# A change to a kernel

A Trainium2 kernel in raw Bass. Each change is traced through the code before it is run; then its result is given, and at the end why.

## The inputs

From the reference program:

~~~python
D_MODEL = 1024
BATCH = 1
SEQ = 512
DEPTH = 1
GRID_W = 64
CTX_LEN = 256
H_RET = 4
RET_DK = 128
RET_DV = 128
RET_W = H_RET * RET_DV
H_GDN = 4
GDN_DK = 128
GDN_DV = 128
GDN_W = H_GDN * GDN_DV
SHORT_CONV = 3
CHUNK = 128
ROPE_BASE = 10000.0
N_STATE = 2 * RET_W + 2 * GDN_W + 4 * H_GDN
N_QUERY = 2 * RET_W + 2 * GDN_W + 2 * D_MODEL
N_IN = N_STATE + N_QUERY
N_EXPERTS = 64
TOP_K = 8
N_GROUPS = 8
TOPK_GROUPS = 4
D_EXPERT = 256
D_SHARED = 256
ROUTED_SCALE = 2.5
EXPERT_BLOCK = 128
EPS = 1e-6
D_MIX = D_MODEL
CONV_CH = D_MIX // 2
CONV_WIDTH = 31
N_HEADS = 8
HEAD_DIM = (D_MIX - CONV_CH) // N_HEADS
ATTN_W = N_HEADS * HEAD_DIM
NA_ROWS = 8
NA_COLS = 16
QB_W = 16
KB_W = 32
N_EXPERTS_2 = 16
D_EXPERT_2 = 2048
EC_FACTOR = 2
N_MOD = 6
NEG_INF = -1e30
W_IN_COLS = 2 * CONV_CH + 3 * ATTN_W
_drawn_inputs = setup_inputs
def setup_inputs(seed=0):
    out = dict(first_inputs(seed))
    for name, value in second_inputs(seed + 1).items():
        if name != "x":
            out[name + "_2"] = value
    return out
def setup_inputs(seed=0):
    import zlib
    import numpy as np
    out = dict(_drawn_inputs(seed))
    spreads = {}
    factors = {'norm_mix_post': 3.65,
     'norm_ffn_post': 5.486,
     'ret_gn_w': 4.362,
     'gdn_norm_w': 4.1,
     'ctx_2': 3.268,
     'b_mod_2': 4.5,
     'norm_mix_g_2': 8.0,
     'conv_b_2': 8.0,
     'conv_ln_g_2': 8.0,
     'conv_ln_b_2': 8.0,
     'rpb_2': 8.0,
     'norm_ffn_g_2': 8.0}
    for name, (base, spread) in spreads.items():
        noise = np.random.default_rng([zlib.crc32(name.encode()), seed]).standard_normal(out[name].shape)
        drawn = base * np.exp(spread * noise) if base else spread * noise
        out[name] = jnp.asarray(drawn.astype(out[name].dtype))
    for name, factor in factors.items():
        out[name] = (out[name] * factor).astype(out[name].dtype)
    return out
~~~

## The kernel

This version passes the check below. Parts that the changes do not touch are left out, as marked.

~~~python
from contextlib import ExitStack
import concourse.bass as bass
import numpy as np
from concourse import mybir
ALU = mybir.AluOpType
ACT = mybir.ActivationFunctionType
F32 = mybir.dt.float32
I32 = mybir.dt.int32
U32 = mybir.dt.uint32
AX = mybir.AxisListType.X
EPS = 1e-6
NX, NC = 4, 2
# ... lines 13 to 54 left out
    cols, at = {}, 0
# ... lines 56 to 61 left out
class Signal:
    def __init__(self, sem, unit):
        self.sem, self.unit, self.n, self.table, self.total = sem, unit, 0, {}, None
    def up(self, *step):
        self.n += self.unit
        assert self.total is None or self.n <= self.table[step], (step, self.n)
        if self.total is None:
            self.table[step] = self.n
        return self.sem, self.unit
    def at(self, *step):
        return self.sem, self.table[step] if self.total is not None else 0
# ... lines 73 to 76 left out
class Signals:
    def __init__(self, nc, ctx):
        self.nc, self.ctx, self.by = nc, ctx, {}
    def __call__(self, name, unit=1):
        if name not in self.by:
            self.by[name] = Signal(self.ctx.enter_context(self.nc.semaphore(name)), unit)
        return self.by[name]
    def dma(self, name):
        return self(name, 16)
# ... lines 86 to 91 left out
class Area:
    def __init__(self, arena, lo, hi):
        self.arena, self.at, self.hi = arena, lo, hi
# ... lines 95 to 107 left out
class Kernel:
    W = 53100
    def __init__(self, nc, ctx, I, out):
        self.nc, self.I, self.out = nc, I, out
        self.S = Signals(nc, ctx)
        self.arena = ctx.enter_context(nc.sbuf_tensor("arena", [128, self.W], F32))
        self.ps = [ctx.enter_context(nc.psum_tensor(f"b{i}", [128, 512], F32)) for i in range(8)]
        cst = Area(self.arena, 0, self.W)
        self.CT = cst(NCONST)
        self.C = {k: self.CT[:, a:a + n] for k, (a, n) in CCOLS.items()}
        self.ident = self.C["ident"]
        self.C["iota64"] = self.C["iota"][:, 0:64]
        self.X0 = cst.at
        self.X = cst(4096).rearrange("p (t d) -> p t d", t=4)
        self.R0 = cst.at
        self.G1, self.A2, self.S2, self.G2 = cst(1024), cst(1024), cst(1024), cst(1024)
        self.msb = cst(1536).rearrange("p (b n) -> p b n", b=3)
        self.small, self.small_at = cst(1024), 0
        self.base1 = cst.at
        ar = self.area(self.base1)
# ... lines 128 to 133 stand in the diff
        self.modd = dram("modd", [128, 3, 512], F32)
# ... lines 135 to 138 left out
    def area(self, lo, hi=None):
        return Area(self.arena, lo, hi or self.W)
    def tiny(self, n):
        self.small_at += n
        assert self.small_at <= 1024
        return self.small[:, self.small_at - n:self.small_at]
class Norm:
    def __init__(self, K, name, tiles, bufs, trash, ssc, dstT, banks, shared=True):
        self.shared = shared
        self.K, self.name, self.tiles, self.bufs, self.trash = K, name, tiles, bufs, trash
        self.ssc, self.dstT, self.banks = ssc, dstT, banks
        S = K.S
        self.mm, self.dve, self.act, self.pool = S("norm_mm"), S("norm_dve"), S("norm_act"), S("norm_pool")
    def bank(self, i, half):
# ... lines 153 to 158 left out
        e.activation(r, r, ACT.Sqrt, bias=self.K.eps, scale=1.0 / 1024).then_inc(*self.act.up(n, "rms", i))
    def scale(self, e, i):
        n, nb, r = self.name, len(self.bufs), self.ssc[:, i:i + 1]
        src, A, _, _ = self.tiles[i]
# ... lines 163 to 171 left out
        e.tensor_tensor(b, b, self.tiles[i][2], ALU.add).then_inc(*(self.pool if self.shared else self.dve).up(n, "row", i))
    def row(self, e, i):
        e.wait_ge(*(self.pool if self.shared else self.dve).at(self.name, "row", i))
    def transpose(self, e, i):
        n, nb, N = self.name, len(self.bufs), len(self.banks)
        self.row(e, i)
        for half in range(2):
            before = 2 * i + half - N
# ... lines 180 to 221 left out
    def done(self, e):
        self.out(e, len(self.tiles) - 1)
class Rows:
    def __init__(self, K, name, rows, gains, banks):
        self.K, self.name, self.rows, self.gains, self.banks = K, name, rows, gains, banks
        S = K.S
        self.mm, self.dve, self.act = S("rows_mm"), S("rows_dve"), S("rows_act")
    def spread(self, e, n):
        N = len(self.banks)
        _, j, sel, _, _ = self.rows[n]
# ... lines 232 to 240 left out
    def take_act(self, e, n):
        dst, _, _, gain, _ = self.rows[n]
# ... lines 243 to 247 left out
    def take_dve(self, e, n):
        dst, _, _, gain, plus = self.rows[n]
# ... lines 250 to 256 left out
    def done(self, e):
        for n, row in enumerate(self.rows):
            last = all((r[3] is None) != (row[3] is None) for r in self.rows[n + 1:])
            if last:
                e.wait_ge(*(self.act if row[3] is None else self.dve).at(self.name, n, 1))
def first_rows(K):
    S, C, I, ps, msb = K.S, K.C, K.I, K.ps, K.msb
    ar = K.area(K.keep1)
    A1x, S1x, A1c, S1c = ar(1024), ar(1024), ar(1024), ar(1024)
    cx = ar(2048).rearrange("p (t d) -> p t d", t=2)
    gains = ar(1024).rearrange("p (n d) -> p n d", n=1)
    ring = [ar(6144) for _ in range(3)]
    ss = K.tiny(6)
    piece = lambda k: ring[k // 3][:, (k % 3) * 2048:(k % 3 + 1) * 2048]
    came_w = [S.dma(f"modw{k}") for k in range(8)]
    came_c, came_c2, came_b, came_const = S.dma("cvec"), S.dma("cvec2"), S.dma("modb"), S.dma("consts")
    came_gain, came_x, came_cx = S.dma("gains"), S.dma("x"), S.dma("cx")
    mm, dve, act_ = S("first_mm"), S("first_dve"), S("first_act")
    rows = Rows(K, "first", [(S1c, 0, "selc", None, 0.0), (A1c, 1, "selc", 0, 1.0),
                             (S1x, 0, "selx", None, 0.0), (A1x, 1, "selx", 0, 1.0)], gains, range(3, 8))
# ... lines 277 to 283 stand in the diff
        e.dma_start(msb[:, 0, :], I["bmod"][:, 0, :]).then_inc(*came_b.up("first"))
        for k in range(0, 8, 2):
            e.dma_start(piece(k), I["w_mod"][0, k]).then_inc(*came_w[k].up())
        e.dma_start(K.CT, I["consts"]).then_inc(*came_const.up())
        e.dma_start(cx, I["ctx"].rearrange("(t p) d -> p t d", p=128)).then_inc(*came_cx.up("first"))
    def act(e):
        for k in range(1, 8, 2):
            e.dma_start(piece(k), I["w_mod"][0, k]).then_inc(*came_w[k].up())
# ... lines 292 to 294 left out
        e.activation(K.scT[0], K.scT[0], ACT.Silu).then_inc(*act_.up("silu", 0))
        e.wait_ge(*came_c2.at())
        e.activation(K.scT[1], K.scT[1], ACT.Silu).then_inc(*act_.up("silu", 1))
# ... lines 298 to 305 left out
                e.wait_ge(*came_cx.at("first"))
# ... lines 307 to 312 stand in the diff
            r = slice(32 * g, 32 * g + 2)
            e.tensor_tensor(msb[r, 0, :], ps[0][r, :], msb[r, 0, :], ALU.add).then_inc(*dve.up("row", g))
# ... lines 315 to 322 left out
    def pe(e):
        e.wait_ge(*act_.at("silu", 0))
        for k in range(8):
            e.wait_ge(*came_w[k].at())
            quarters = piece(k).rearrange("p (f g y) -> p g f y", f=2, g=4)
            for g in range(4):
                x = e.matmul(ps[0][32 * g:32 * g + 2, :].rearrange("p (f y) -> p f y", f=2), K.scT[0][:, k, :],
                             quarters[:, g], start=(k == 0), stop=(k == 7), skip_group_check=True)
        x.then_inc(*mm.up("rows"))
        e.wait_ge(*came_const.at())
        e.wait_ge(*dve.at("row", 3))
        for n in range(4):
            rows.spread(e, n)
        rows.done(e)
        norm.transposes(e)
    return pe, dve_, act, pool, sp
def projections(K):
    S, C, I, ps, HT = K.S, K.C, K.I, K.ps, K.HT
    ar = K.area(K.keep1)
    K.FM = FM = ar(12 * 772).rearrange("p (b n) -> p b n", b=12)
    K.RK = RK = ar(3072).rearrange("p (t n) -> p t n", t=6)
    K.RV = RV = ar(3072).rearrange("p (t n) -> p t n", t=6)
    K.RQ = RQ = ar(2048).rearrange("p (t n) -> p t n", t=4)
    GABf = ar(96)
    K.GAB = GABf.rearrange("p (t n) -> p t n", t=6)
    K.keep2 = ar.at
    ar(128)
    cw = ar(36).rearrange("p (b n) -> p b n", b=12)
    wr = [ar(4096).rearrange("p (k n) -> p k n", k=8) for _ in range(2)]
# ... lines 352 to 357 stand in the diff
    came_ab, came_cw, came_lg = S.dma("wab"), S.dma("convw"), S.dma("decays")
    mm, dve, act_, pool_ = S("proj_mm"), S("proj_dve"), S("proj_act"), S("proj_pool")
    K.proj_act, K.proj_dve, K.proj_pool, K.came_lg = act_, dve, pool_, came_lg
    SC = 128.0 ** -0.5
    groups = []
# ... lines 363 to 377 stand in the diff
        e.wait_ge(*K.first_mm.at("rows"))
        e.dma_start(wab, I["w_ab"]).then_inc(*came_ab.up())
        e.dma_start(cw, I["convw"]).then_inc(*came_cw.up())
        e.dma_start(lgs, I["small"]).then_inc(*came_lg.up())
        for ci in range(1, 7):
# ... lines 383 to 396 stand in the diff
                for t in range(6):
                    x = e.matmul(p[:, t * 16:(t + 1) * 16], abT[:, hs(t)], C["pick"], start=True, stop=True)
                x.then_inc(*mm.up(i))
                continue
            for k in range(8):
                if kind == "abT":
                    _, lo, n = where
                    r = slice(32 * (k % 4), 32 * (k % 4) + 32)
                    x = e.matmul(p[r, 0:n], wab[:, k, :], HT[:, k, lo:lo + n], start=(k < 4), stop=(k >= 4), skip_group_check=True)
                elif kind in "gvq":
                    f, lo, n = where
                    x = e.matmul(p[:, 0:n], w[:, k, hs(f)], HT[:, k, lo:lo + n], start=(k == 0), stop=(k == 7))
                else:
                    x = e.matmul(p[:, :], HT[:, k, hs(where)], w[:, k, :], start=(k == 0), stop=(k == 7))
            x.then_inc(*mm.up(i))
    def width(i):
        kind, where = groups[i][0], groups[i][3]
# ... lines 414 to 421 left out
    def act(e):
        K.norm1.done(e)
        for i, g in enumerate(groups):
            if g[1] == 4 and i == of(4)[0]:
                for b in range(12):
                    n = 772 if b < 8 else 514
                    e.wait_ge(*dve.at("conv", b))
                    e.activation(FM[:, b, 1:n - 1], cv[b % 2][:, 1:n - 1], ACT.Silu).then_inc(*act_.up("silu", b))
            if g[4] == "A":
# ... lines 431 to 443 stand in the diff
            mid = tmp[:, 1:n - 1]
            if b >= 2:
                e.wait_ge(*act_.at("silu", b - 2))
# ... lines 447 to 450 left out
            e.wait_ge(*dve.at("tap", b, 1))
            e.scalar_tensor_tensor(out=mid, in0=src[:, 2:n], scalar=cw[:, b, 2:3], in1=mid,
# ... lines 453 to 463 stand in the diff
    K.rope_q = Rope(K, "q", RQ)
    return pe, dve_, act, pool, sp
class Rope:
    def __init__(self, K, name, M):
        C, S = K.C, K.S
        self.name, self.v, self.g = name, S("rope_dve"), S("rope_pool")
        self.cos = C["cos"].rearrange("p (t o d) -> p t o d", t=4, o=1).broadcast_to([128, 4, 4, 64])
        self.sin = C["sin"].rearrange("p (t o d) -> p t o d", t=4, o=1).broadcast_to([128, 4, 4, 64])
        self.u = [K.arena[:, K.X0 + k * 1024:K.X0 + (k + 1) * 1024].rearrange("p (t h d) -> p t h d", t=4, h=4) for k in range(3)]
        h4 = M[:, 0:4, :].rearrange("p t (h z d) -> p t h z d", h=4, z=2)
        self.t1, self.t2 = h4[:, :, :, 0, :], h4[:, :, :, 1, :]
    def dve(self, e):
# ... lines 476 to 481 left out
        e.tensor_tensor(self.t2, self.t2, u[0], ALU.add).then_inc(*v.up(n, "done"))
    def pool(self, e):
        n, g, u = self.name, self.g, self.u
# ... lines 485 to 540 stand in the diff
    ar(128), ar(36)
    K.KT = KT = ar(3072).rearrange("p (h n) -> p h n", h=4)
    K.QT = QT = ar(2048).rearrange("p (h n) -> p h n", h=4)
    K.KM = KM = ar(3072).rearrange("p (t n) -> p t n", t=6)
    K.VM = VM = ar(3072).rearrange("p (t n) -> p t n", t=6)
    K.keep3 = ar.at
    GQ = K.arena[:, K.R0:K.R0 + 2048].rearrange("p (t n) -> p t n", t=4)
# ... lines 548 to 550 left out
    mm, dve, act_, pool_ = S("heads_mm"), S("heads_dve"), S("heads_act"), S("heads_pool")
    K.heads_mm, K.heads_dve, K.heads_act, K.heads_pool = mm, dve, act_, pool_
    col = lambda t: 1 + 128 * t if t < 4 else 515 + 128 * (t - 4)
    groups = [("v", t) for t in range(6)] + [("k", t) for t in range(6)] + [("q", t) for t in range(4)]
    groups += [("rq", t) for t in range(4)]
    groups += [("kt", t) for t in range(6)] + [("qt", t) for t in range(4)]
    dst = {"v": VM, "k": KM, "q": GQ}
    dstT = {"kt": KT, "qt": QT}
    N_TM = 16
# ... lines 560 to 566 stand in the diff
                e.wait_ge(*by(i - 7).at("out", i - 7))
            if (kind, t) == ("kt", 0):
                e.wait_ge(*dve.at("l2", "k"))
            if (kind, t) == ("qt", 0):
                e.wait_ge(*dve.at("l2", "q"))
            p = ps[i % 7]
            if kind == "rq":
                if t == 0:
                    e.wait_ge(*K.came_wrq.at(6))
                for k in range(8):
                    x = e.matmul(p[:, :], K.HT[:, k, hs(t)], K.wrq[:, k, :], start=(k == 0), stop=(k == 7))
                x.then_inc(*mm.up(i))
                continue
            for h in range(4):
                if kind in "vkq":
                    src = FM[:, "kvq".index(kind) * 4 + h, col(t):col(t) + 128]
                else:
                    src = (KM if kind == "kt" else GQ)[:, t, hs(h)]
                x = e.transpose(p[:, hs(h)], src, K.ident)
            x.then_inc(*mm.up(i))
    def target(i):
        kind, t = groups[i]
        if kind == "rq":
            return K.RQ[:, t, :], ps[i % 7][:, :]
        if kind in dst:
# ... lines 592 to 608 left out
        e.tensor_reduce(r, sqs[:, 0:n * 128].rearrange("p (a d) -> p a d", d=128), AX, ALU.add).then_inc(*dve.up("sum", name))
# ... lines 610 to 632 left out
        for name, M, tiles, last in (("k", KM, 6, 11), ("q", GQ, 4, 15)):
# ... lines 634 to 643 left out
    def sp(e):
        pass
    return pe, dve_, act, pool, sp
def all_of(e, *signals):
    for s in signals:
        e.wait_ge(*s.end())
def retention(K):
    S, C, ps = K.S, K.C, K.ps
    RK, RV, RQ, FM, GAB = K.RK, K.RV, K.RQ, K.FM, K.GAB
# ... lines 653 to 660 left out
    ar = K.area(K.keep3)
    QS = [ar(512), ar(512)]
    K.keep4 = ar.at
    ra = K.area(K.R0, K.R0 + 4096)
    K.RO = RO = ra(2048).rearrange("p (t n) -> p t n", t=4)
    K.GO = ra(2048).rearrange("p (t n) -> p t n", t=4)
    tmpd = heads(QS[0])
    RKT = FM[:, 4:8, :].rearrange("p b n -> p (b n)")[:, 0:3072].rearrange("p (h n) -> p h n", h=4)
    RQT = FM[:, 8:11, :].rearrange("p b n -> p (b n)")[:, 0:2048].rearrange("p (h n) -> p h n", h=4)
    K.LA = LA = K.tiny(48).rearrange("p (t n) -> p t n", t=6)
    K.BE = BE = K.tiny(48).rearrange("p (t n) -> p t n", t=6)
# ... lines 672 to 674 left out
    mm, dve, act_, pool_ = S("ret_mm"), S("ret_dve"), S("ret_act"), S("ret_pool")
    K.ret = (mm, dve, act_, pool_)
    orders = ((4, 5, 0, 1, 2, 3), (5, 4, 3, 2, 1, 0))
    T = [("kt", t) for t in range(6)] + [("qt", t) for t in range(4)]
    groups = T + [("scan", s, d) for s in range(5) for d in range(2)]
    groups += [("sc", 0), ("sc", 1), ("o", 0), ("sc", 2), ("o", 1), ("sc", 3), ("o", 2), ("o", 3)]
    bank = {g: ps[i % 7] for i, g in enumerate(groups)}
# ... lines 682 to 725 left out
    def act(e):
# ... lines 727 to 736 left out
        for i, g in enumerate(T):
            if i % 2 == 0:
                e.wait_ge(*mm.at(*g))
                dst = (RKT if g[0] == "kt" else RQT)[:, :, g[1] * 128:g[1] * 128 + 128]
# ... lines 741 to 750 left out
    def dve_(e):
# ... lines 752 to 755 left out
        e.tensor_tensor(DT, DT, per_col(C["up"], 4), ALU.mult).then_inc(*dve.up("dt", 0))
        e.tensor_tensor(tmpd, tmpd, per_col(C["lo"], 4), ALU.mult).then_inc(*dve.up("dt", 1))
        e.wait_ge(*dve.now())
        e.tensor_tensor(DT, DT, tmpd, ALU.add).then_inc(*dve.up("dt", 2))
        for i, g in enumerate(T):
            if i % 2 == 1:
                e.wait_ge(*mm.at(*g))
                dst = (RKT if g[0] == "kt" else RQT)[:, :, g[1] * 128:g[1] * 128 + 128]
                e.tensor_copy(dst, heads(bank[g][:, :])).then_inc(*dve.up("out", g))
        e.wait_ge(*act_.at("cd"))
        for s in range(5):
# ... lines 767 to 771 left out
            for d in range(2):
                p, dst = bank["scan", s, d], state(s, d)
# ... lines 774 to 785 left out
        e.tensor_scalar(w2, w1, 2.0, None, ALU.add).then_inc(*dve.up("sp", 0))
# ... lines 787 to 789 left out
        e.tensor_tensor(w1, w1, w2, ALU.mult).then_inc(*dve.up("sp", 2))
        e.wait_ge(*dve.now())
        e.tensor_tensor(w2, w1, w1, ALU.mult).then_inc(*dve.up("sp", 3))
        e.wait_ge(*dve.now())
        e.tensor_scalar(w3, w2, 1.0 / 19, 1.0 / 17, ALU.mult, ALU.add).then_inc(*dve.up("sp", 4))
# ... lines 795 to 800 left out
        e.scalar_tensor_tensor(out=w3, in0=w3, scalar=2.0, in1=w1, op0=ALU.mult, op1=ALU.mult).then_inc(*dve.up("sp", 5))
        e.wait_ge(*dve.now())
        e.scalar_tensor_tensor(out=LA, in0=LA, scalar=0.0, in1=w3, op0=ALU.max, op1=ALU.add).then_inc(*dve.up("sp", 6))
# ... lines 804 to 822 left out
    def sp(e):
        pass
    return pe, dve_, act, pool, sp
def delta_rule(K):
    S, C, ps = K.S, K.C, K.ps
    KT, QT, KM, VM, LA, BE, GO = K.KT, K.QT, K.KM, K.VM, K.LA, K.BE, K.GO
    gw = K.area(K.keep1, K.keep2)
    gl = K.area(K.X0, K.X0 + 4096)
    S_ = [gl(512), gl(512)]
    sets = [{n: gw(512) for n in ("A", "AA", "XX", "bv", "kt", "ET", "EG")} for _ in range(3)]
    for x in sets:
        x["BT"], x["off"] = gw(256), gw(256)
# ... lines 835 to 845 stand in the diff
            units.append((s, d, ((4, 5, 0, 1, 2, 3) if d == 0 else (5, 4, 3, 2, 1, 0))[s]))
    LAG, PHASES = 6, 18
    ticks = LAG * 11 + PHASES
    first = {}
    for n, (s, d, t) in enumerate(units):
# ... lines 851 to 861 left out
    def large_uses(n, ph):
# ... lines 863 to 871 left out
        if ph == 16:
            return ["V"]
        if ph == 17:
# ... lines 875 to 882 stand in the diff
            e.wait_ge(*dve.at(n, "rest"))
# ... lines 884 to 888 left out
    def free(e, n, u):
        if (n, u) in before:
            evacuated(e, before[n, u])
        return bank[n, u]
# ... lines 893 to 898 left out
    def pe(e):
        all_of(e, *K.ret)
        for tick in range(ticks):
            for n, ph in under_way(tick):
                for u in small_uses(n, ph):
                    pe_small(e, n, u)
# ... lines 905 to 912 stand in the diff
        X, XT, P, BT = B["XX"][:, 0:256], B["XX"][:, 256:512], B["A"][:, 0:256], B["BT"]
        kind, lv = u
        p = free(e, n, u)
# ... lines 916 to 994 left out
        for tick in range(ticks):
# ... lines 996 to 1012 left out
    def act_large(e, n, ph):
# ... lines 1014 to 1026 left out
        elif ph == 2:
            p = heads(bank[n, "T"][:, :])
            e.wait_ge(*dve.at(n, "K"))
            for b in range(2):
                e.activation(h64(B["AA"][half(b), 0:256]), heads(B["A"])[half(b), :, half(b)], ACT.Copy).then_inc(*act_.up(n, "blocks", b))
# ... lines 1032 to 1035 left out
        elif ph == 17 and t < 4 and first[t] == n:
            e.wait_ge(*mm.at(n, "O"))
            e.activation(GO[:, t, :], bank[n, "O"][:, :], ACT.Copy).then_inc(*act_.up(n, "O"))
    def dve_(e):
        all_of(e, *K.ret)
        for d in range(2):
            e.memset(XTF[d], 0.0).then_inc(*dve.up("clear", d))
        for tick in range(ticks):
            for n, ph in under_way(tick):
# ... lines 1045 to 1052 stand in the diff
        XX = B["XX"]
        if ph == 3:
# ... lines 1055 to 1057 left out
            e.tensor_tensor(XX.rearrange("p (u h n) -> p u h n", u=2, h=4), B["AA"].rearrange("p (u h n) -> p u h n", u=2, h=4), pair,
                            ALU.mult).then_inc(*dve.up(n, "X0"))
# ... lines 1060 to 1062 left out
        elif 4 <= ph < 12 and ph % 2:
            u = ("XX", (ph - 3) // 2)
            e.wait_ge(*mm.at(n, u))
            e.tensor_tensor(XX, XX, bank[n, u][:, :], ALU.subtract).then_inc(*dve.up(n, u))
# ... lines 1067 to 1092 left out
            e.tensor_scalar(B["A"], B["ET"], 0.0, None, ALU.max).then_inc(*dve.up(n, "A"))
# ... lines 1094 to 1101 left out
                e.scalar_tensor_tensor(out=B["A"][:, hs(h)], in0=bank[n, "K"][:, hs(h)], scalar=be[:, h:h + 1], in1=B["A"][:, hs(h)],
                                       op0=ALU.mult, op1=ALU.mult).then_inc(*dve.up(n, "K"))
# ... lines 1104 to 1125 left out
                    e.tensor_copy(S_[d], p[:, :]).then_inc(*dve.up(n, "S"))
# ... lines 1127 to 1130 left out
                    e.tensor_tensor(S_[d], S_[d], p[:, :], ALU.add).then_inc(*dve.up(n, "S"))
    def pool(e):
        all_of(e, *K.ret)
        for tick in range(ticks):
# ... lines 1135 to 1157 left out
    def pool_large(e, n, ph):
        s, d, t = units[n]
        B = sets[n % 3]
        inclT, stri = ("up", "slo") if d == 0 else ("lo", "sup")
        if ph == 0:
            e.wait_ge(*act_.at(n, "A"))
            e.tensor_tensor(heads(B["A"]), heads(B["A"]), per_col(C[stri], 4), ALU.mult).then_inc(*pool_.up(n, "A"))
        elif ph == 1 and t < 4:
# ... lines 1166 to 1175 stand in the diff
    RO, GO = K.RO, K.GO
    ar = K.area(K.keep1)
    RYT = heads(ar(2048))
    GYT = heads(ar(2048))
    RG = ar(2048).rearrange("p (t n) -> p t n", t=4)
    GZ = ar(2048).rearrange("p (t n) -> p t n", t=4)
    GT = ar(8192).rearrange("p (t n) -> p t n", t=4)
    gw2 = ar(1024)
# ... lines 1184 to 1195 stand in the diff
    K.ssm = ssm = K.tiny(12)
    RO3 = RO.rearrange("p t (h d) -> p (t h) d", h=4)
    GO3 = GO.rearrange("p t (h d) -> p (t h) d", h=4)
    q1 = K.arena[:, K.X0:K.X0 + 2048].rearrange("p (a d) -> p a d", a=16)
    q2 = K.arena[:, K.X0 + 2048:K.X0 + 4096].rearrange("p (a d) -> p a d", a=16)
    MT = K.area(K.keep1)(4096).rearrange("p (k n) -> p k n", k=8)
# ... lines 1202 to 1204 left out
    mm, dve, act_, pool_ = S("out_mm"), S("out_dve"), S("out_act"), S("out_pool")
    K.mix = (mm, dve, act_, pool_)
    K.came_rows = came_rows
    chunks = [I["w_in"][c] for c in range(6, 12)] + [I["w_ro"], I["w_go"], I["w_o"][0], I["w_o"][1]]
    gains = GT[:, :, 1024:2048]
    rows = Rows(K, "out", [(K.G1, 2, "selx", 1, 0.0), (K.S2, 3, "selx", None, 0.0), (K.A2, 4, "selx", 2, 1.0),
                           (K.G2, 5, "selx", 3, 0.0)], gains, range(3, 8))
    rows2 = Rows(K, "block2", [(S1c, 0, "selc", None, 0.0), (A1c, 1, "selc", 0, 1.0), (K.S1x, 0, "selx", None, 0.0),
                               (K.A1x, 1, "selx", 0, 1.0)], gw2.rearrange("p (n d) -> p n d", n=1), range(4, 8))
    norm_c = Norm(K, "mix2c", [(cx[:, i, :], A1c, S1c, i * 128) for i in range(2)], cbufs, RGf[:, 0:1024],
                  ss2[:, 4:6], HTc, range(4))
    norm = Norm(K, "ffn1", [(X[:, t, :], K.A2, K.S2, t * 128) for t in range(4)],
                [GZf[:, 0:1024], GZf[:, 1024:2048], RGf[:, 1024:2048], RGf[:, 0:1024]], RGf[:, 0:1024],
                ssm[:, 4:8], K.H2T, (0, 1, 2, 3, 6, 7, 4, 5))
    K.norm2, K.rows_first2 = norm, rows2
# ... lines 1220 to 1225 stand in the diff
    bank = {g: ps[i % 8] for i, g in enumerate(groups)}
# ... lines 1227 to 1232 stand in the diff
            e.wait_ge(*dve.at(*g))
        else:
# ... lines 1235 to 1241 stand in the diff
                e.wait_ge(*mm.at("go", 3, 1))
# ... lines 1243 to 1252 stand in the diff
        e.wait_ge(*pool_.at("gy", 1))
# ... lines 1254 to 1260 stand in the diff
                e.wait_ge(*mm.at("wo", 3, 0))
                e.dma_start(wr[2], I["w_in_2"][4]).then_inc(*came_w[2].up("v"))
            e.wait_ge(*norm.pool.at("ffn1", "row", t))
# ... lines 1264 to 1270 stand in the diff
            p = bank[g]
            if g[0] == "gate":
                _, n, t = g
                if t == 0:
                    e.wait_ge(*came_w[n % 3].at(n))
# ... lines 1276 to 1281 stand in the diff
                else:
# ... lines 1283 to 1361 left out
    def act(e):
        all_of(e, *K.gdn)
        for n in range(6):
            for t in range(4):
                e.wait_ge(*mm.at("gate", n, t))
                dst = (RG, GZ)[n][:, t, :] if n < 2 else GT[:, t, (n - 2) * 512:(n - 1) * 512]
# ... lines 1368 to 1372 left out
        for kind, dst in (("ryt", RYT), ("gyt", GYT)):
# ... lines 1374 to 1416 left out
    def take(e, kind, i):
        e.wait_ge(*mm.at(kind, i))
        if kind == "k":
            e.activation(KFc[:, i, :], ps[(4, 5, 0, 1)[i]][:, 0:256], ACT.Copy).then_inc(*act_.up(kind, i))
        else:
            e.activation(VTc[:, i, :], ps[2 + i][:, :], ACT.Copy).then_inc(*act_.up(kind, i))
    def dve_(e):
# ... lines 1424 to 1432 left out
        e.tensor_reduce(r2, q1, AX, ALU.add).then_inc(*dve.up("sum"))
        e.wait_ge(*pool_.at("sq"))
        e.tensor_reduce(r3, q2, AX, ALU.add).then_inc(*dve.up("sums"))
# ... lines 1436 to 1442 left out
        e.tensor_tensor(RO, RO, per_col(gw2[:, 0:512], 4), ALU.mult).then_inc(*dve.up("ry", 1))
# ... lines 1444 to 1449 stand in the diff
                e.tensor_copy(dst[:, :, hs(t)], heads(bank[kind, t][:, :])).then_inc(*dve.up(kind, t))
        e.wait_ge(*act_.at("gate", 5, 3))
        for t in range(4):
            for c in range(2):
                for kind, at in (("ro", 0), ("go", 1024)):
                    cs = slice(at + c * 512, at + (c + 1) * 512)
                    e.wait_ge(*mm.at(kind, t, c))
                    e.tensor_tensor(GT[:, t, cs], GT[:, t, cs], bank[kind, t, c][:, :], ALU.mult).then_inc(*dve.up(kind, t, c))
# ... lines 1458 to 1461 left out
        for t in range(4):
            e.wait_ge(*mm.at("mt", t, 1))
            e.tensor_copy(MT[:, 4:8, hs(t)], heads(bank["mt", t, 1][:, :])).then_inc(*dve.up("mt", t, 1))
# ... lines 1465 to 1513 left out
MID = 48
MORE = 56
def experts(K):
    S, C, I, ps = K.S, K.C, K.I, K.ps
# ... lines 1518 to 1520 left out
    ar = K.area(K.keep1)
    ar(4096)
    GUB, DNB = [], []
    for _ in range(3):
        GUB.append(ar(4096).rearrange("p (k n) -> p k n", k=8))
        DNB.append(ar(2048).rearrange("p (k n) -> p k n", k=2))
    K.after_ring = ar.at
# ... lines 1528 to 1532 left out
    rows = K.area(K.R0, K.R0 + 3072)
# ... lines 1534 to 1559 left out
    mm, dve, act_, pool_ = S("moe_mm"), S("moe_dve"), S("moe_act"), S("moe_pool")
# ... lines 1561 to 1567 left out
    blocks = [(w, b) for w, r in enumerate(ranks, 1) for b in ((r, 64 + r) if r < RANKS2 else (r,))]
# ... lines 1569 to 1582 left out
    def load(e, w):
        n, r = number[w], place_of(w)
        if w:
            ex = 0 if isinstance(e, Count) else e.value_load(ERK.bitcast(I32)[0:1, ranks[w - 1]:ranks[w - 1] + 1], min_val=0, max_val=63)
        if n >= 3:
            freed(e, n, "gu")
        e.dma_start(GUB[r], I["w_gu"][bass.ds(ex, 1)][0] if w else I["w_gus"]).then_inc(*came_gu[r].up(w))
        if n >= 3:
            freed(e, n, "dn")
        e.dma_start(DNB[r], I["w_dn"][bass.ds(ex, 1)][0] if w else I["w_dns"]).then_inc(*came_dn[r].up(w))
# ... lines 1593 to 2087 left out
    def sp(e):
        all_of(e, *K.moe)
        for t in range(4):
            for i, Y in enumerate((YA, YB, YC)):
                e.dma_start(Y[t], tile[i][t]).then_inc(*came_y[3 * t + i].up("y", t))
    def begin(e):
        e.wait_ge(*came_y[0].at("y", 0))
    def pe(e):
        begin(e)
# ... lines 2097 to 2173 left out
    def sp(e):
        for ci in range(5):
            if ci == 2:
                norm.done(e)
                e.wait_ge(*K.comb.at("x", 3))
            if ci >= 3:
                e.wait_ge(*mm.at(number["sg" if ci == 3 else "v", 3]))
            e.dma_start(wr[place[ci]], I["w_in_2"][chunk[ci]]).then_inc(*came_w[place[ci]].up(ci))
            if ci == 2:
                e.dma_start(cw, I["convw_2"]).then_inc(*came_cw.up())
                e.dma_start(lnr, I["lnr_2"]).then_inc(*K.came_ln.up())
                e.dma_start(gain, I["gains_2"][:, 1, :]).then_inc(*came_gain.up("second"))
# ... lines 2186 to 2279 left out
    def sp(e):
        all_of(e, *K.proj2)
        for c in range(5):
            if c == 4:
                e.wait_ge(*mm.at("values", 2, 5))
                for i in range(2):
                    e.dma_start(wo[i], I["w_out_2"][i]).then_inc(*came_wo[i].up())
                continue
            if c >= 2:
                e.wait_ge(*dve.at("bias", 4 * (c - 2) + 3, 1))
            for h in (2 * c, 2 * c + 1):
                e.dma_start(RPB[h % 4], I["rpb_2"][h]).then_inc(*came_r[h % 4].up(h))
# ... lines 2292 to 2317 left out
    def pe(e):
        all_of(e, *K.proj2)
        for n in range(20):
            if n < 16:
                scores(e, n)
            if 1 <= n <= 16:
                spread(e, n - 1)
            if n >= 5 and n % 4 != 0:
                values(e, (n - 5) // 4, ((0, 1), (2, 3), (4, 5))[n % 4 - 1])
            if n == 0:
                for t in range(4):
                    if t >= 2:
                        e.wait_ge(*act_.at("ym", t - 2))
                    for b in range(4):
                        x = e.transpose(ps[6 + t % 2][:, hs(b)], CY[:, b, hs(t)], K.ident)
                    x.then_inc(*mm.up("ym", t))
# ... lines 2334 to 2547 left out
def experts2(K):
# ... lines 2549 to 2568 left out
    NR = len(slots)
# ... lines 2570 to 2932 left out
~~~

## The check

Each version is built for the chip and then run in the instruction-level simulator with its race detector on. The run must end, and the outputs must be finite and agree with the reference within bounds. A version can fail by a data race, a semaphore race, a deadlock, NaN or inf, wrong values, a read of memory that it has not written, or a refusal by the build. The simulator fills memory that was never written with NaN and refuses most reads of bytes that still belong to an earlier tile. The race detector takes semaphore waits and drains, with what follows from them, as order. Queue order serves between TensorE's matmuls and transposes, except in the row-tile case below; on another engine it does not order a compute instruction's write after an earlier compute instruction's read, whatever the distance. It also counts as data races, when nothing orders them, two engines on one PSUM bank and 32-partition quadrant, reads included; two matmuls from different row tiles of one tiling mode into one bank and quadrant; and two Pool instructions in which different Q7 cores both read or both write the same 16 partitions, the cores being counted from each operand's start partition. A wait on an engine's compute instruction covers its earlier compute instructions. Most reads of SBUF or PSUM bytes last written under another tensor's name are refused, padding included.

## Change 1, to the kernel above

~~~diff
--- before.py
+++ after.py
@@ -128,6 +128,7 @@
         self.HT = ar(8 * 768).rearrange("p (k n) -> p k n", k=8)
         self.keep1 = ar.at
         self.eps = self.tiny(1)
+        self.which = self.tiny(4)
         self.scT = [self.tiny(16).rearrange("p (k n) -> p k n", k=8) for _ in range(2)]
         dram = lambda name, shape, t: nc.dram_tensor(name, shape, t).ap()
         self.yd = [dram(f"yd{i}", [1024, 512], F32) for i in range(3)]
@@ -277,7 +278,7 @@
     hb = [ring[0][:, i * 1024:(i + 1) * 1024] for i in range(3)]
     norm = Norm(K, "mix1", [(K.X[:, i, :], A1x, S1x, i * 128) if i < 4 else (cx[:, i - 4, :], A1c, S1c, i * 128)
                             for i in range(6)], hb, ring[1][:, 0:1024], ss, K.HT, range(8), shared=False)
-    K.norm1, K.first_mm = norm, mm
+    K.norm1, K.first_mm, K.first_act, K.first_dve = norm, mm, act_, dve
     def sp(e):
         e.dma_start(K.scT[0], I["cT"]).then_inc(*came_c.up())
         e.dma_start(K.scT[1], I["cT_2"]).then_inc(*came_c2.up())
@@ -307,6 +308,8 @@
         norm.run_act(e, ready)
     def dve_(e):
         e.memset(K.eps, EPS).then_inc(*dve.up("eps"))
+        for i, v in enumerate((1.0, 0.0, 0.0, 1.0)):
+            e.memset(K.which[:, i:i + 1], v).then_inc(*dve.up("which", i))
         e.wait_ge(*came_b.at("first"))
         e.wait_ge(*mm.at("rows"))
         for g in range(4):
@@ -352,6 +355,14 @@
     cv = [ar(772), ar(772)]
     wab = ar(256).rearrange("p (k n) -> p k n", k=8)
     abT = cv[0]
+    free = K.area(ar.at)
+    ring = [free(2048), free(2048), K.arena[:, K.X0:K.X0 + 2048]]
+    sums = [K.arena[:, K.R0:K.R0 + 2048], K.arena[:, K.R0 + 2048:K.R0 + 4096], K.arena[:, K.X0 + 2048:K.X0 + 4096]]
+    mres = K.arena[:, K.W - 512:K.W]
+    assert free.at <= K.W - 512
+    mods = ModSums(K, "mods", [(I["w_mod"], I["bmod"], K.scT[0], 1, 1, K.msb[:, 1, :]), (I["w_mod"], I["bmod"], K.scT[0], 2, 1, K.msb[:, 2, :]),
+                               (I["w_mod_2"], I["bmod_2"], K.scT[1], 0, 2, mres)], ring, [sums[0:1], sums[1:2], sums[0::2]])
+    K.mods = mods
     lgs = K.tiny(24)
     K.lg, K.alog, K.dtb = lgs[:, 0:8], lgs[:, 8:16], lgs[:, 16:24]
     came_w = [S.dma("win0"), S.dma("win1")]
@@ -363,15 +374,21 @@
     for ci, (kind, b0) in enumerate((("g", 0), ("v", 4), ("q", 8)), 1):
         for f in range(4):
             for lo, n, at in ((0, 512, 1), (512, 256, 515))[:1 if kind == "q" else 2]:
-                groups.append((kind, ci, FM[:, b0 + f, at:at + n], (f, lo, n), "A" if len(groups) % 2 == 0 else "V"))
+                if (kind, f, lo) in (("v", 2, 0), ("q", 2, 0)):
+                    groups.append(("mod", 7, None, int(kind == "q"), "M"))
+                groups.append((kind, ci, FM[:, b0 + f, at:at + n], (f, lo, n), "A" if (f + lo // 512) % 2 == 0 else "V"))
             if (kind, f) == ("v", 0):
                 groups.append(("ab", 0, GABf, None, "V"))
         if ci == 1:
             groups += [("abT", 0, abT[:, lo:lo + n], (0, lo, n), by) for lo, n, by in ((0, 512, "A"), (512, 256, "V"))]
     for ci, (kind, M, tiles) in enumerate((("rk", RK, 6), ("rv", RV, 6)), 4):
         groups += [(kind, ci, M[:, t, :], t, "A") for t in range(tiles)]
+        if kind == "rv":
+            groups.insert(len(groups) - 2, ("mod", 7, None, 2, "M"))
     of = lambda ci: [i for i, g in enumerate(groups) if g[1] == ci]
     by = lambda i: act_ if groups[i][4] == "A" else dve
+    vs = [i for i, g in enumerate(groups) if g[4] == "V"]
+    turns = {i: range(mods.N * n // len(vs), mods.N * (n + 1) // len(vs)) for n, i in enumerate(vs)}
     parts = [i for i, g in enumerate(groups) if g[0] == "abT"]
     chunk = {1: 2, 2: 3, 3: 5, 4: 0, 5: 1, 6: 4}
     def sp(e):
@@ -383,14 +400,29 @@
             if ci > 2:
                 e.wait_ge(*mm.at(of(ci - 2)[-1]))
             e.dma_start(wr[ci % 2], I["w_in"][chunk[ci]].rearrange("p (k n) -> p k n", k=8)).then_inc(*came_w[ci % 2].up(ci))
+            if ci == 2:
+                for j in range(3):
+                    mods.bias(e, j)
+            if 2 <= ci <= 4:
+                for n in range(8 * (ci - 2), 8 * (ci - 1)):
+                    if n == 2:
+                        K.norm1.done(e)
+                    mods.load(e, n)
+        mods.store(e, 2)
     def pe(e):
         K.norm1.done(e)
         for i, (kind, ci, dst, where, _) in enumerate(groups):
-            if i == of(ci)[0]:
+            if i == of(ci)[0] and kind != "mod":
                 e.wait_ge(*(came_w[ci % 2].at(ci) if ci else came_ab.at()))
             if i >= 8:
-                e.wait_ge(*by(i - 8).at("out", i - 8))
+                if groups[i - 8][0] == "mod":
+                    e.wait_ge(*mods.dve.at(mods.name, "row", groups[i - 8][3], 3))
+                else:
+                    e.wait_ge(*by(i - 8).at("out", i - 8))
             p, w = ps[i % 8], wr[ci % 2]
+            if kind == "mod":
+                mods.row(e, where, p)
+                continue
             if kind == "ab":
                 for j in parts:
                     e.wait_ge(*by(j).at("out", j))
@@ -431,13 +463,18 @@
                 take_act(e, i)
     def dve_(e):
         K.norm1.done(e)
-        for i, g in enumerate(groups):
-            if g[1] < 4 and g[4] == "V":
+        e.wait_ge(*K.first_act.at("silu", 1))
+        for i in range(of(4)[0]):
+            if groups[i][0] == "mod":
+                mods.take(e, groups[i][3], ps[i % 8])
+            if i in turns:
                 take_dve(e, i)
+                for n in turns[i]:
+                    mods.add(e, n)
         e.wait_ge(*came_cw.at())
         e.wait_ge(*pool_.at("pad", 3))
-        e.wait_ge(*act_.at("out", of(3)[-1] if groups[of(3)[-1]][4] == "A" else of(3)[-2]))
-        e.wait_ge(*dve.at("out", of(3)[-1] if groups[of(3)[-1]][4] == "V" else of(3)[-2]))
+        e.wait_ge(*act_.at("out", [i for i in of(3) if groups[i][4] == "A"][-1]))
+        e.wait_ge(*dve.at("out", vs[-1]))
         for b in range(12):
             n = 772 if b < 8 else 514
             src, tmp = FM[:, b, 0:n], cv[b % 2]
@@ -453,11 +490,15 @@
                                    op0=ALU.mult, op1=ALU.add).then_inc(*dve.up("conv", b))
         e.wait_ge(*act_.at("out", of(4)[-1]))
         K.rope_k.dve(e)
+        for i, g in enumerate(groups):
+            if g[0] == "mod" and g[3] == 2:
+                mods.take(e, 2, ps[i % 8])
     def pool(e):
         K.norm1.done(e)
         for n, c in enumerate((0, 513, 514, 771)):
             e.memset(FM[:, :, c:c + 1], 0.0).then_inc(*pool_.up("pad", n))
         e.wait_ge(*act_.at("out", of(4)[-1]))
+        e.wait_ge(*mods.dve.at(mods.name, "sum", mods.N - 1, 1))
         K.rope_k.pool(e)
     K.wrq, K.came_wrq = wr[0], came_w[0]
     K.rope_k = Rope(K, "k", RK)
@@ -485,56 +526,61 @@
         e.tensor_tensor(u[1], self.t2, self.sin, ALU.mult).then_inc(*g.up(n, "t2s"))
         e.wait_ge(*g.at(n, "t2s"))
         e.tensor_tensor(self.t2, self.t2, self.cos, ALU.mult).then_inc(*g.up(n, "t2c"))
-class ModRows:
-    def __init__(self, K, mring, mres):
-        S, I = K.S, K.I
-        self.K, self.mring = K, mring
-        blocks = [(I["w_mod"], I["bmod"], 0, b, K.msb[:, b, :]) for b in (1, 2)]
-        blocks += [(I["w_mod_2"], I["bmod_2"], 1, b, mres) for b in range(3)]
-        self.blocks = blocks
-        self.pieces = [(j, hf, k) for j in range(5) for hf in range(2) for k in range(8)]
-        self.came = [S.dma("modp0"), S.dma("modp1")]
-        self.came_b, self.out = S.dma("modbias"), S.dma("modout")
-        self.mm, self.dve = S("modrow_mm"), S("modrow_dve")
+class ModSums:
+    def __init__(self, K, name, jobs, ring, accs):
+        S = K.S
+        self.K, self.name, self.jobs, self.ring, self.accs = K, name, jobs, ring, accs
+        self.came = [S.dma(f"modw{i}") for i in range(len(ring))]
+        self.came_b = [S.dma(f"modw{4 + j}") for j in range(len(jobs))]
+        self.out = S.dma("modw7")
+        self.mm, self.dve = S("modsum_mm"), S("modsum_dve")
+        self.N = 8 * len(jobs)
+    def bias(self, e, j):
+        _, bm, _, b, _, dst = self.jobs[j]
+        e.dma_start(dst, bm[:, b, :]).then_inc(*self.came_b[j].up(self.name))
     def load(self, e, n):
-        if n < len(self.pieces):
-            j, hf, k = self.pieces[n]
-            w, _, _, b, _ = self.blocks[j]
-            if n >= 2:
-                e.wait_ge(*self.mm.at(n - 2))
-            e.dma_start(self.mring[n % 2], w[b, k, :, hf * 1024:(hf + 1) * 1024]).then_inc(*self.came[n % 2].up(n))
-    def sp(self, e, n):
-        j = n // 16
-        _, bm, _, b, dst = self.blocks[j]
-        if n == 0:
-            self.load(e, 0)
-            self.load(e, 1)
-        if n % 16 == 0:
-            if j > 2:
-                e.wait_ge(*self.out.at(j - 1))
-            e.dma_start(dst, bm[:, b, :]).then_inc(*self.came_b.up(j))
-        self.load(e, n + 2)
-        if n % 16 == 15 and j >= 2:
-            e.wait_ge(*self.dve.at(j, 3))
-            e.dma_start(self.K.modd[:, b, :], dst).then_inc(*self.out.up(j))
-    def pe(self, e, n):
-        j, hf, k = self.pieces[n]
-        e.wait_ge(*self.came[n % 2].at(n))
-        if n % 16 == 0 and n:
-            e.wait_ge(*self.dve.at(j - 1, 3))
+        R = len(self.ring)
+        w, _, _, b, _, _ = self.jobs[n // 8]
+        if n >= R:
+            e.wait_ge(*self.dve.at(self.name, "sum", n - R, self.jobs[(n - R) // 8][4] - 1))
+        e.dma_start(self.ring[n % R], w[b, n % 8]).then_inc(*self.came[n % R].up(self.name, n))
+    def add(self, e, n):
+        j, k = n // 8, n % 8
+        _, _, scT, _, conds, _ = self.jobs[j]
+        piece = self.ring[n % len(self.ring)]
+        e.wait_ge(*self.came[n % len(self.ring)].at(self.name, n))
+        for i in range(conds):
+            acc, c = self.accs[j][i], scT[:, k, i:i + 1]
+            if k == 0:
+                if j >= 2 and self.accs[j - 2][0] is acc:
+                    e.wait_ge(*self.mm.at(self.name, "row", j - 2))
+                    e.wait_ge(*self.dve.at(self.name, "sum", 8 * j - 9, 0))
+                x = e.tensor_scalar(acc, piece, c, None, ALU.mult)
+            else:
+                e.wait_ge(*self.dve.at(self.name, "sum", n - 1, i))
+                x = e.scalar_tensor_tensor(out=acc, in0=piece, scalar=c, in1=acc, op0=ALU.mult, op1=ALU.add)
+            x.then_inc(*self.dve.up(self.name, "sum", n, i))
+    def row(self, e, j, p):
+        conds = self.jobs[j][4]
+        e.wait_ge(*self.dve.at(self.name, "sum", 8 * j + 7, conds - 1))
         for g in range(4):
-            x = e.matmul(self.K.ps[7][32 * g:32 * g + 2, hf * 256:(hf + 1) * 256], self.K.scT[self.blocks[j][2]][:, k, :],
-                         self.mring[n % 2][:, g * 256:(g + 1) * 256], start=(k == 0), stop=(k == 7), skip_group_check=True)
-        x.then_inc(*self.mm.up(n))
-    def take(self, e, n):
-        if n % 16 == 15:
-            j = n // 16
-            d = self.blocks[j][4]
-            e.wait_ge(*self.mm.at(n))
-            e.wait_ge(*self.came_b.at(j))
-            for g in range(4):
-                r = slice(32 * g, 32 * g + 2)
-                e.tensor_tensor(d[r, :], self.K.ps[7][r, :], d[r, :], ALU.add).then_inc(*self.dve.up(j, g))
+            for i in range(conds):
+                lhsT = self.K.C["ones"][:, 0:2] if conds == 1 else self.K.which[:, 2 * i:2 * i + 2]
+                x = e.matmul(p[32 * g:32 * g + 2, :].rearrange("p (f y) -> p f y", f=2), lhsT,
+                             self.accs[j][i].rearrange("p (f g y) -> p g f y", f=2, g=4)[:, g],
+                             start=(i == 0), stop=(i == conds - 1), skip_group_check=True)
+        x.then_inc(*self.mm.up(self.name, "row", j))
+    def take(self, e, j, p):
+        d = self.jobs[j][5]
+        e.wait_ge(*self.mm.at(self.name, "row", j))
+        e.wait_ge(*self.came_b[j].at(self.name))
+        for g in range(4):
+            r = slice(32 * g, 32 * g + 2)
+            e.tensor_tensor(d[r, :], p[r, :], d[r, :], ALU.add).then_inc(*self.dve.up(self.name, "row", j, g))
+    def store(self, e, j):
+        _, _, _, b, _, d = self.jobs[j]
+        e.wait_ge(*self.dve.at(self.name, "row", j, 3))
+        e.dma_start(self.K.modd[:, b, :], d).then_inc(*self.out.up(self.name, j))
 def by_heads(K):
     S, FM, ps = K.S, K.FM, K.ps
     ar = K.area(K.keep2)
@@ -560,7 +606,7 @@
     on_act = lambda i: i % 2 == 0 or groups[i][0] == "rq"
     by = lambda i: act_ if on_act(i) else dve
     def pe(e):
-        for s in (K.proj_dve, K.proj_act, K.proj_pool):
+        for s in (K.proj_dve, K.proj_act, K.proj_pool, K.mods.dve):
             e.wait_ge(*s.end())
         for i, (kind, t) in enumerate(groups):
             if i >= 7:
@@ -835,11 +881,8 @@
         x["vn"], x["qe"] = gl(512), gl(512)
         x["g"], x["eg"], x["neg"] = K.tiny(4), K.tiny(4), K.tiny(8)
     XTF = [gw(512), gw(512)]
-    mring = [K.arena[:, K.keep4:K.keep4 + 1024], K.arena[:, K.keep4 + 1024:K.keep4 + 2048]]
-    rows = ModRows(K, mring, gw(512))
     mm, dve, act_, pool_ = S("gdn_mm"), S("gdn_dve"), S("gdn_act"), S("gdn_pool")
     K.gdn = (mm, dve, act_, pool_)
-    K.modrows = rows
     units = []
     for s in range(6):
         for d in range(2):
@@ -875,8 +918,8 @@
             return (["O"] if t < 4 else []) + (["S"] if s < 5 else [])
         return []
     order = [(n, u) for tick in range(ticks) for uses in (small_uses, large_uses) for n, ph in under_way(tick) for u in uses(n, ph)]
-    bank = {x: ps[i % 7] for i, x in enumerate(order)}
-    before = {x: order[i - 7] for i, x in enumerate(order) if i >= 7}
+    bank = {x: ps[i % 8] for i, x in enumerate(order)}
+    before = {x: order[i - 8] for i, x in enumerate(order) if i >= 8}
     def evacuated(e, x):
         n, u = x
         if u == "G":
@@ -905,8 +948,6 @@
             for n, ph in under_way(tick):
                 for u in large_uses(n, ph):
                     pe_large(e, n, u)
-            if tick < len(rows.pieces):
-                rows.pe(e, tick)
     def pe_small(e, n, u):
         s, d, t = units[n]
         B = sets[n % 3]
@@ -1045,8 +1086,6 @@
                 dve_small(e, n, ph)
             for n, ph in under_way(tick):
                 dve_large(e, n, ph)
-            if tick < len(rows.pieces):
-                rows.take(e, tick)
     def dve_small(e, n, ph):
         s, d, t = units[n]
         B = sets[n % 3]
@@ -1166,10 +1205,7 @@
             e.wait_ge(*act_.at(n, "ET"))
             e.tensor_tensor(heads(B["ET"]), heads(B["ET"]), per_col(C[inclT], 4), ALU.mult).then_inc(*pool_.up(n, "ET"))
     def sp(e):
-        all_of(e, *K.ret)
-        for tick in range(ticks):
-            if tick < len(rows.pieces):
-                rows.sp(e, tick)
+        pass
     return pe, dve_, act, pool, sp
 def mixer_out(K):
     S, C, I, ps, HT, X = K.S, K.C, K.I, K.ps, K.HT, K.X
@@ -1184,12 +1220,16 @@
     wr = [ar(4096) for _ in range(3)]
     cx = ar(2048).rearrange("p (t d) -> p t d", t=2)
     A1c, S1c = GT[:, 2, 1024:2048], GT[:, 3, 1024:2048]
+    mres = [ar(512), ar(512)]
     GZf, RGf = GZ.rearrange("p t n -> p (t n)"), RG.rearrange("p t n -> p (t n)")
     RYf, GYf = RYT.rearrange("p h n -> p (h n)"), GYT.rearrange("p h n -> p (h n)")
     K.KFc = KFc = RYf[:, 0:1024].rearrange("p (b n) -> p b n", b=4)
     K.VTc = VTc = RYf[:, 1024:2048].rearrange("p (t n) -> p t n", t=2)
     K.A1x, K.S1x = GYf[:, 0:1024], GYf[:, 1024:2048]
     cbufs = [GT[:, i, 1024:2048] for i in range(2)]
+    mods = ModSums(K, "more", [(I["w_mod_2"], I["bmod_2"], K.scT[1], 1 + j, 1, mres[j]) for j in range(2)],
+                   [GYf, K.arena[:, K.X0:K.X0 + 2048], K.arena[:, K.X0 + 2048:K.X0 + 4096]],
+                   [[RYf], [cx.rearrange("p t d -> p (t d)")]])
     K.ss2 = ss2 = K.tiny(20)
     K.H2T = K.area(K.base1)(4096).rearrange("p (k n) -> p k n", k=8)
     r1, r2, r3 = K.tiny(16), K.tiny(16), K.tiny(16)
@@ -1220,6 +1260,7 @@
     came_cx, came_gain2, K.came_h2 = S.dma("cx2"), S.dma("gains2"), S.dma("h2rows")
     kept = K.came_h2
     groups = [("gate", n, t) for n in range(6) for t in range(4)]
+    groups[20:20] = [("mod", j) for j in range(2)]
     groups += [("ryt", t) for t in range(4)] + [("gyt", t) for t in range(4)]
     groups += [(k, t, c) for t in range(4) for c in range(2) for k in ("ro", "go")]
     groups += [("mt", t, h) for t in range(4) for h in range(2)]
@@ -1227,6 +1268,8 @@
     def evacuated(e, g):
         if g[0] == "gate":
             e.wait_ge(*act_.at(*g))
+        elif g[0] == "mod":
+            e.wait_ge(*mods.dve.at(mods.name, "row", g[1], 3))
         elif g[0] in ("ryt", "gyt"):
             e.wait_ge(*(act_ if g[1] % 2 == 0 else dve).at(*g))
         elif g[0] in ("ro", "go"):
@@ -1235,7 +1278,6 @@
             e.wait_ge(*(dve if g[2] else act_).at(*g))
     def sp(e):
         all_of(e, *K.gdn)
-        all_of(e, K.modrows.mm, K.modrows.dve)
         e.dma_start(gw2, I["gnw"]).then_inc(*came_gnw.up())
         for n in range(10):
             if n == 9:
@@ -1243,10 +1285,27 @@
             elif n >= 3:
                 e.wait_ge(*mm.at("gate", n - 3, 3))
             e.dma_start(wr[n % 3], chunks[n]).then_inc(*came_w[n % 3].up(n))
+            if n == 2:
+                mods.bias(e, 0)
+                mods.bias(e, 1)
+                mods.load(e, 0)
+                e.wait_ge(*dve.at("sums"))
+                mods.load(e, 1)
+                mods.load(e, 2)
+            if n == 3:
+                for q in range(3, 10):
+                    mods.load(e, q)
             if n == 4:
-                e.wait_ge(*dve.at("sums"))
+                for q in range(10, 16):
+                    mods.load(e, q)
+            if n == 6:
+                e.wait_ge(*mods.dve.at(mods.name, "sum", 15, 0))
                 e.dma_start(X, I["x"].rearrange("(t p) d -> p t d", p=128)).then_inc(*came_x.up("again"))
+            if n == 7:
+                e.wait_ge(*mods.mm.at(mods.name, "row", 1))
                 e.dma_start(cx, I["ctx_2"].rearrange("(t p) d -> p t d", p=128)).then_inc(*came_cx.up("block2"))
+                mods.store(e, 0)
+                mods.store(e, 1)
         e.dma_start(wr[1], I["w_in_2"][3]).then_inc(*came_w[1].up("k"))
         e.wait_ge(*mm.at("mt", 3, 1))
         e.dma_start(gains, I["gains"]).then_inc(*came_gain.up("out"))
@@ -1254,7 +1313,7 @@
         e.wait_ge(*dve.at("ry", 1))
         e.dma_start(gw2, I["gains_2"][:, 0, :]).then_inc(*came_gain2.up("first"))
         rows.done(e)
-        all_of(e, K.modrows.out)
+        all_of(e, mods.out)
         e.dma_start(K.msb, K.modd).then_inc(*came_rows.up())
         for t in range(4):
             if t == 3:
@@ -1264,7 +1323,6 @@
             e.dma_start(K.h2d[t * 128:(t + 1) * 128, :], norm.bufs[t]).then_inc(*kept.up(t))
     def pe(e):
         all_of(e, *K.gdn[1:])
-        all_of(e, K.modrows.dve)
         for i, g in enumerate(groups):
             if i >= 8:
                 evacuated(e, groups[i - 8])
@@ -1276,6 +1334,9 @@
                 w = wr[n % 3].rearrange("p (k n) -> p k n", k=8)
                 for k in range(8):
                     x = e.matmul(p[:, :], HT[:, k, hs(t)], w[:, k, :], start=(k == 0), stop=(k == 7))
+            elif g[0] == "mod":
+                mods.row(e, g[1], p)
+                continue
             elif g[0] in ("ryt", "gyt"):
                 if g[0] == "ryt":
                     e.wait_ge(*dve.at("ry"))
@@ -1444,6 +1505,10 @@
         e.wait_ge(*dve.now())
         e.wait_ge(*act_.at("gate", 0, 3))
         e.tensor_tensor(RO, RO, RG, ALU.mult).then_inc(*dve.up("ry"))
+        for n in range(mods.N):
+            mods.add(e, n)
+        for j in range(2):
+            mods.take(e, j, bank["mod", j])
         for kind, dst in (("ryt", RYT), ("gyt", GYT)):
             for t in (1, 3):
                 e.wait_ge(*mm.at(kind, t))
~~~

### Trace

1. Hunks in order.
 - Kernel: `K.which`, four more columns of `small`.
 - first_rows: exports `first_act` and `first_dve`; four memsets of `which`.
 - projections layout: two free rings, X and R0 aliased as ring/sums, `mres` at the arena's top, `ModSums "mods"`.
 - projections groups: three "mod" groups, A/V rule changed, `turns`.
 - projections sp/pe/dve/pool: bias, load, row, add, take and store added; a pool wait added.
 - `ModRows` replaced by `ModSums`, on semaphores modw0-2, modw4-6, modw7, modsum_mm and modsum_dve.
 - by_heads pe: also waits `K.mods.dve` `.end()`.
 - delta_rule: ModRows work removed, 8 banks instead of 7.
 - mixer_out: `mres`, `ModSums "more"`, two "mod" groups, loads, stores, adds and takes; old modrows waits removed.

2. `which`: written by VectorE before "row" 3, which the first PE stage awaits. `which[:, 0:2]` is (1,0) and `[:, 2:4]` is (0,1), so the two conditions land in rows 0 and 1. With conds 1, `ones` puts condition 0 in both rows; blocks 1 and 2 are read by "selx" only. `ones` and NCONST are in left-out lines. In `row`, each g has its own quadrant, and `start=(i == 0)` clears only that bank and quadrant, as the Trainium skill's PSUM page gives it. The fp32 operands come from SBUF. Legal.

3. Space. projections: 17552+128+36+8192+1544+256 = 27708 words past keep1, plus 4096 is 31804. first_rows ends at 25600 past keep1, so the free rings touch none of it. NCONST is not printed, so the total against 53100 cannot be formed.

4. Groups by number: g 0-7, abT 8-9, v 10-11, ab 12, v 13-14, mod0 15, v 16-19, q 20-21, mod1 22, q 23-24, rk 25-30, rv 31-34, mod2 35, rv 36-37. V groups: 1,2,5,6,9,11,12,13,17,18,21,24, which is 12, so two adds each. Adds 0,1 follow group 1; 10,11 follow group 11; 22,23 follow group 24.

5. Does the sp queue block projections? At ci 2 it loads 0-7; load 7 waits sum 4, made after group 5, which needs only ci 1 weights. At ci 3 load 15 waits sum 12, after group 12 (ab, plus ci 2). At ci 4 load 16 needs group 19's matmul, which needs output 11, and load 23 waits sum 20, after group 21 with ci 3 loaded. Row 0 needs sum 7, row 1 sum 15. No cycle here.

6. DMA semaphores. modw0 stands at 16 from first_rows; sp waits `K.first_mm.at("rows")`, after every PE wait on it, before load 0 raises it to 32. Load 3 waits sum 0, which had waited on 32. One transfer per slot in flight. modw7 gets 32, 48, 64, and is awaited by `all_of(e, mods.out)`. No mixed wait.

7. Buffers in `add`. Job 2 reuses sums[0]; `self.accs[j - 2][0] is acc` holds, so add 16 waits row 0 and sum 15. Each later add waits sum n-1 of its own i. Load 2 into X waits norm1.done. `scT` is covered by the wait on "silu" 1.

8. Is sums[2] (X0+2048 to X0+4096) safe from `rope_k`? Its `u[2]` is X0+2048 to X0+3072. Rope starts after group 30's output; row 2, group 35, reads sums[2] later, and `mods.take(e, 2, ...)` comes after `rope_k.dve`. No printed wait orders a write of `u[2]` after that matmul. The printed uses are of u[0] and u[1]; the body of Rope.dve is mostly left out, so this stays a possible race.

9. Rope's u[0] and u[1] lie on ring[2]. The last add precedes the conv taps, and the wait on "tap" covers it; pool waits sum 23, i=1. Ordered.

10. by_heads: `for s in (K.proj_dve, K.proj_act, K.proj_pool, K.mods.dve): e.wait_ge(*s.end())`. What number is `end`? Its body is left out. `Signal` holds one count per semaphore; `at` returns 0 until `total` is set, and afterwards `up` checks n against the recorded table. So a counting pass runs first, then the emitting pass. `now` is called as well as `end`, so `end` is not the running count; the field `total` is what it can name.

11. Is that total private to "mods"? `Signals.__call__` returns `self.by[name]`, and both ModSums ask for `S("modsum_dve")`. mods raises it 8+8+16 sums and 3×4 rows: 44. "more" raises it 16 sums and 2×4 rows: 24. The count at the end of the kernel is 68. Other signals awaited by `end` here, such as "proj_dve", belong to one stage.

12. With 68 at by_heads: TensorE stops there before its first transpose. VectorE has raised 44. The missing 24 come from `mods.add` in mixer_out, placed after `e.wait_ge(*act_.at("gate", 0, 3))`. That gate needs mixer_out's `pe`, which stands behind by_heads on the same TensorE queue. VectorE cannot pass by_heads either: its outputs wait for by_heads matmuls. The cycle closes on every schedule.

13. Delta: 8 banks come after `all_of(e, *K.ret)`; bank 7's last user, mod takes, would be behind the by_heads wait. `bank` and `before` both moved to 8. Consistent.

14. mixer_out: load 1 waits "sums" before overwriting q1/q2. Load 9 waits sum 6 and load 15 sum 12, needing gates 0 and 1. Mod rows sit at 20 and 21, before ryt overwrites RYf and gyt GYf; X reload waits sum 15, cx reload row 1. Group 28 waits take 0. Sound by itself, but not reached.

15. Ranking: the wait of step 10 stops on every schedule if `end` is the whole-kernel total, which the counting design implies. The rope overlap of step 8 depends on an unprinted write. Forecast: TensorE in by_heads waits for 68 while only 44 can come, and the run hangs.

Verdict before the run: it deadlocks (chance of passing: 14 in 100).

### Result

The version failed with a data race.

~~~text
RaceCondition: Single-core race (core 0)
READ(arena) without proper synchronization with prior op WRITE(arena) which is DVE instruction #121, but this READ is only synchronized with DVE instructions through #119.
Prior Instruction I-11280 : DVE TensorTensor out=[dt.float32@arena_set+5193:[[53100, 128], [1, 1024]]] in=[dt.float32@arena_set+29305:[[53100, 128], [128, 16], [1, 64]], dt.float32@arena_set+2569:[[53100, 128], [64, 4], [0, 4], [1, 64]]] op=AluOpType.mult  update:S[rope_dve]++1
Current Instruction I-477 :  PE Matmult out=[dt.float32@b3_set:[[512, 2], [1, 512]]] in=[dt.float32@arena_set+5193:[[53100, 128], [1024, 2], [1, 256]], dt.float32@arena_set+12876:[[53100, 128], [1, 2]]] start_tensor_calc=False stop_tensor_calc=True tile_size=(128, 32) tile_position=(0, 0) 
~~~

## Trying a fix

Step 8: the write at 5193 is rope's `u[2]`, inside `sums[2]`, which row 2's Matmult still reads; its take must precede `rope_k.dve`. Steps 11 and 12's shared 68 needs a named wait; likewise `mres[1]` (52297–52809) overlaps stored `mres` (52588 on).

~~~diff
--- before.py
+++ after.py
@@ -490,8 +490,8 @@
                                    op0=ALU.mult, op1=ALU.add).then_inc(*dve.up("conv", b))
         e.wait_ge(*act_.at("out", of(4)[-1]))
-        K.rope_k.dve(e)
         for i, g in enumerate(groups):
             if g[0] == "mod" and g[3] == 2:
                 mods.take(e, 2, ps[i % 8])
+        K.rope_k.dve(e)
     def pool(e):
         K.norm1.done(e)
@@ -607,5 +607,6 @@
     by = lambda i: act_ if on_act(i) else dve
     def pe(e):
-        for s in (K.proj_dve, K.proj_act, K.proj_pool, K.mods.dve):
+        e.wait_ge(*K.mods.dve.at(K.mods.name, "row", 2, 3))
+        for s in (K.proj_dve, K.proj_act, K.proj_pool):
             e.wait_ge(*s.end())
         for i, (kind, t) in enumerate(groups):
@@ -1288,4 +1289,5 @@
             if n == 2:
                 mods.bias(e, 0)
+                e.wait_ge(*K.mods.out.at(K.mods.name, 2))
                 mods.bias(e, 1)
                 mods.load(e, 0)
~~~

The take waits for row 2, so rope's write follows the read. Row 2 needs no rope result: its sums precede the conv taps and ScalarE frees its bank, so no cycle opens. The by_heads wait becomes 44, the count after the take. The store's wait is for 32 on modw7, already issued by the same queue. Left-out lines, in the eight-bank delta stage or mixer_out, remain the main risk. Chance of passing: 77 in 100.

The patched version passed the check.

The run confirms that row 2's take before `K.rope_k.dve(e)` cures the race; the patched version was not run on a chip. Rope's VectorE part now follows the matmuls of the rv groups before mod2. The named wait, whose need rests on the left-out `end`, and the `modw7` wait were not tested alone; both DMAs share a queue, and within one ring a later packet's write comes after an earlier packet's read, so the latter may add order beyond need, unless the packets on the same bytes go to different DMA engines.

## Why change 1 failed

Bytes may be overwritten only by a write that is ordered, directly or through other waits, after their last reader on another engine. VectorE's wait for group 30 does not cover the later group 35. Before the change, projections kept no sums in X.

A chip is at risk: engines run in parallel, and the Trainium skill's overview calls unsynchronised access to the same memory a real hazard. A rope product in place of the accumulated piece would spoil `mres`.

The trace in hindsight. Step 8 held the fault: "No printed wait orders a write of `u[2]` after that matmul." It then left it as "a possible race" because "The printed uses are of u[0] and u[1]". But `for k in range(3)` makes `u[2]` a Rope scratch too, so the missing order deserved more weight.

Step 15 ranked wrongly. Even if step 12's deadlock is real, TensorE meets mod2's row in projections before the by_heads wait, so the race is reached first. The order of the two on that queue was not checked.

Steps 10 to 12 are neither confirmed nor refuted: the failing run stopped earlier, and the patched version replaces `K.mods.dve` in the `end()` loop by a wait on `"row", 2, 3`.

Step 13's "bank 7's last user, mod takes" is false: takes use banks 7, 6 and 3, and bank 7's last projections user is group 31. Step 7's "sum 15" is false too: `8 * j - 9` at j = 2 is 7, the last sum of job 0, which is the right one for sums[0]. Step 12's "missing 24" do not come from `mods.add` alone: by step 11's count it makes 16 of them, and `mods.take` makes the other 8. Step 14's "Sound by itself" did not compare `mres[1]` with the bytes that `mods.store(e, 2)` still reads.

To carry over. When a change parks accumulators on bytes that later code uses as scratch, check that every write to that scratch is ordered, directly or through other waits, after the accumulators' last reader, and rank competing faults by where the blocked engine's queue meets them.
